# A change to a kernel

A Trainium2 kernel in raw Bass. Each change is traced through the code before it is run; then its result is given, and at the end why.

## The inputs

From the reference program:

~~~python
D_MODEL = 1024
BATCH = 1
SEQ = 512
DEPTH = 1
D_SSM = 512
SSM_GROUP = 16
N_SSM_GROUPS = D_SSM // SSM_GROUP
SSM_STATE = 64
D_ATTN = 512
HEAD_DIM = 64
N_HEADS = D_ATTN // HEAD_DIM
D_MIX = D_SSM + D_ATTN
D_IN = D_SSM + 3 * D_ATTN
MOBA_BLOCK = 256
MOBA_TOPK = 3
Q_CHUNK = 32
N_BUCKETS = 32
MAX_DISTANCE = 128
N_MEM = 256
X_HEADS = 4
X_HEAD_DIM = 128
D_X = X_HEADS * X_HEAD_DIM
D_FF = 2816
CONV_W = 3
EPS = 1e-6
NEG = -1e30
kernel_name = 'hybrid_s5_moba_memxattn_convffn'
~~~

The reference program's inputs, by name, type and shape:

~~~text
x: float32 [1, 512, 1024]
mem: float32 [1, 256, 1024]
norm_mix: float32 [1, 1024]
w_in: float32 [1, 1024, 2048]
attn_qn: float32 [1, 64]
attn_kn: float32 [1, 64]
ssm_lam_re: float32 [1, 32, 64]
ssm_lam_im: float32 [1, 32, 64]
ssm_log_step: float32 [1, 32]
ssm_b_re: float32 [1, 32, 64, 16]
ssm_b_im: float32 [1, 32, 64, 16]
ssm_c_re: float32 [1, 32, 16, 64]
ssm_c_im: float32 [1, 32, 16, 64]
ssm_d: float32 [1, 512]
ssm_w_glu: float32 [1, 512, 512]
ssm_b_glu: float32 [1, 512]
gnorm_ssm: float32 [1, 512]
gnorm_attn: float32 [1, 512]
w_out: float32 [1, 1024, 1024]
rel_bias: float32 [32, 8]
norm_xattn: float32 [1, 1024]
norm_mem: float32 [1, 1024]
x_wq: float32 [1, 1024, 512]
x_wkv: float32 [1, 1024, 1024]
x_wo: float32 [1, 512, 1024]
x_qn: float32 [1, 128]
x_kn: float32 [1, 128]
norm_ffn: float32 [1, 1024]
ffn_w_up: float32 [1, 1024, 5632]
ffn_conv_w: float32 [1, 3, 1, 5632]
ffn_conv_b: float32 [1, 5632]
ffn_w_down: float32 [1, 2816, 1024]
~~~

## The kernel

This version passes the check below. Parts that the changes do not touch are left out, as marked.

~~~python
import math
from contextlib import ExitStack
import numpy as np
import concourse.bass as bass
from concourse import mybir
T = 512
TT = T // 128
D = 1024
KD = D // 128
DS = 512
G, CG, NS = 32, 16, 64
GP = G // 2
H, HD = 8, 64
M = 256
# ... lines 15 to 23 left out
QG = 8
# ... lines 25 to 31 left out
_at = 0
for _n, _k in GAINS:
    COL[_n] = _at
    _at += _k
NG = _at
U_SSM, U_Q, U_K, U_V, U_MK, U_MV = 0, 4, 8, 12, 16, 20
U_GLU, U_OUT, U_XQ, U_XO, U_UP, U_DOWN = 24, 26, 34, 38, 42, 86
U_OA = U_OUT + 4
U_END = U_DOWN + FT
GLU_AT = [8, 10, 12, 14]
SS_AT, MK_ROWS_AT = 19, 2
GELU_A, GELU_B = 0.7978845608028654, 0.044715
SOUT_AT = [(16, 0, 0), (16, 0, 1), (18, 1, 0), (20, 0, 2), (20, 0, 3), (22, 1, 2), (22, 1, 1), (24, 1, 3), (24, 2, 0),
           (26, 2, 2), (26, 2, 1), (28, 2, 3), (28, 3, 0), (30, 3, 1), (30, 3, 2), (30, 3, 3)]
G_ADD_AT = [20, 20, 23, 25, 27, 29]
XO_AT = [5, 6, 7, 8]
SPLIT_AT = {0: 22, 1: 23, 3: 24, 4: 25, 9: 26, 11: 27, 13: 28, 16: 29, 29: 30, 31: 31}
YA_AT = [20, 22, 27]
MAGIC = 12582912.0
TURN1 = 6.28125
TURN2 = round((2 * math.pi - TURN1) * 2 ** 22) / 2 ** 22
# ... lines 53 to 68 left out
def layer(nc, A, out):
# ... lines 70 to 76 left out
    with ctx:
        def sb(name, shape, dt=f32):
# ... lines 79 to 95 left out
        nmx = sb("nmx", [128, 64])
        lsum = sb("lsum", [128, 48])
        rl = sb("rl", [128, TT * H])
        gq = sb("gq", [128, 1])
        pbuf = sb("pbuf", [128, 4, T])
# ... lines 101 to 113 left out
        bias = region(0, H, 512)
        R0 = 4096
        ca = region(R0, 2, 2, QP * (L + 1) * CG)
        kt = region(R0 + 3328, QG, 128)
# ... lines 118 to 128 left out
        ptb = region(R0, 4, 512)
# ... lines 130 to 144 left out
        qk = region(R1 + 2048, TT, 512)
        sg = region(R1 + 2048, 4, 512)
        gffn = region(0, D)
        xbc = qk[:, 2, :]
# ... lines 149 to 154 left out
        qT = region(R2, 4, T)
        kT = region(R2 + 2048, 4, T)
        head_sq = {"q": pbuf, "k": kT}
# ... lines 158 to 199 left out
        ym_ready = sem("ym_ready")
        logit_ready, pv_done = sem("logit_ready"), sem("pv_done")
        rl_ready, rlrow_ready, ya_ready = sem("rl_ready"), sem("rlrow_ready"), sem("ya_ready")
        yasq_ready, yasum_ready = sem("yasq_ready"), sem("yasum_ready")
        qr_ready = sem("qr_ready")
        conv_ready, gate_ready = sem("conv_ready"), sem("gate_ready")
        hff_ready, res_ready = sem("hff_ready"), sem("res_ready")
# ... lines 207 to 212 stand in the diff
            fills[bank] += 1
        def plan():
            use(4, "nmix"); use(5, "lam")
            for b in range(4):
                use(b, f"xa{b}")
            for b in range(4):
                use(4 + b, f"xc{b}")
            use(6, "cr"); use(7, "cm"); use(4, "xb"); use(5, "par"); use(6, "relb")
            for m in range(4):
                use(m, f"u{m}")
            def four(pre):
                for i in range(4):
                    use(6 + i % 2, f"{pre}{i}")
            for p in "qkv":
                for t in range(TT):
                    use(t, f"{p}{t}")
            for q in range(NQ):
                use(4, f"w1r{q}"); use(5, f"w1i{q}"); use(6, f"ka{q}"); use(7, f"kb{q}")
                use(4, f"vr{q}"); use(5, f"vi{q}")
                if q > 0:
# ... lines 233 to 239 stand in the diff
                use(7, f"pv{t}")
            use(5, "rl3"); use(6, "sa")
            use(0, "mk0"); use(1, "mk1"); use(2, "mv0"); use(0, "mv1")
            use(1, "z0"); use(2, "z1"); use(0, "z2"); use(1, "z3")
            use(3, "kx0"); use(4, "kx1")
            for t in range(TT):
                for half in range(2):
                    use((2 * t + half) % 3, f"g{t}{half}")
            for t in range(TT):
                for half in range(2):
                    use((2 * t + half + 2) % 4, f"o{t}{half}")
                    use(4 + (2 * t + half) % 4, f"x2{t}{half}")
            for t in range(TT):
                use(t % 3, f"qx{t}"); use(QXT_BANK[t], f"qxt{t}")
            for s in range(TT * XH):
                use(3 + s % 3, f"xs{s}"); use(6, f"xp{s}")
            for t in range(TT):
                use(7, f"xpv{t}"); use(XO_BANK[t], f"xo{t}")
                for half in range(2):
                    use(W_BANK[2 * t + half], f"w{t}{half}")
            for t in range(TT):
                for half in range(2):
                    use(4 + (2 * t + half) % 4, f"x3{t}{half}")
            for j in range(2 * FT):
                use(j % 4, f"f{j}")
            for b in range(8):
                use(b, f"d{b}")
        plan()
        DONE = {m: f"u{m}" for m in range(4)}
        DONE.update({U_Q + 3: "q3", U_K + 3: "k3", U_V + 3: "v3", U_MK + 3: "mk1", U_MV + 3: "mv1",
# ... lines 270 to 278 left out
        def fill(pe, name, r=0):
            bank, n = uses[name]
            if n > 0:
                pe.wait_ge(bank_free[bank], r + n)
            return pb[bank]
        def filled(ins, name):
            ins.then_inc(bank_full[uses[name][0]], 1)
        def read(eng, name, r=0):
            bank, n = uses[name]
            eng.wait_ge(bank_full[bank], r + (n + 1))
            return pb[bank]
        def drained(ins, name):
            ins.then_inc(bank_free[uses[name][0]], 1)
        def after_drain(eng, name, r=0):
            bank, n = uses[name]
            eng.wait_ge(bank_free[bank], r + (n + 1))
# ... lines 295 to 308 stand in the diff
        def xp_evac(eng, copy, s):
            if s >= 2:
                t, h = (s - 2) // XH, (s - 2) % XH
                if h == XH - 1:
                    read(eng, f"xpv{t}")
                else:
                    eng.wait_ge(pv_done, X_DONE + s - 1 - t)
            drained(copy(ptb[:, s % 2, 0:M], read(eng, f"xp{s}")[:, 0:M]), f"xp{s}")
# ... lines 317 to 382 left out
        def split_hi(act, u, r=0):
# ... lines 384 to 390 left out
            if g is None:
                ins = nc.scalar.activation(w_unit(u, 0), raw_unit(u), ACT.Copy)
            else:
                for k in range(2):
                    ins = nc.scalar.activation(w_unit(u, 0)[:, k, :], raw_unit(u)[:, k, :], ACT.Copy,
                                               scale=gcol[:, g + k:g + k + 1])
            ins.then_inc(hi_done, 1)
        def split_lo(dve, u, r=0):
            dve.wait_ge(hi_done, r * 4 + (u + 1))
            g = unit_gain(u)
            if g is None:
                ins = nc.vector.tensor_tensor(w_unit(u, 1), raw_unit(u), w_unit(u, 0).bitcast(f32), ALU.subtract)
            else:
                for k in range(2):
                    ins = nc.vector.scalar_tensor_tensor(
                        out=w_unit(u, 1)[:, k, :], in0=raw_unit(u)[:, k, :], scalar=gcol[:, g + k:g + k + 1],
                        in1=w_unit(u, 0)[:, k, :].bitcast(f32), op0=ALU.mult, op1=ALU.subtract)
            ins.then_inc(lo_done, 1)
# ... lines 409 to 421 left out
        EVC, at = {}, 0
# ... lines 423 to 447 left out
        def _(sync):
# ... lines 449 to 463 left out
            sync.dma_start(qk[0:NB + 1, 3, 0:384], A["buckets"]).then_inc(relb_in, 16)
# ... lines 465 to 493 left out
            def t_load(q):
# ... lines 495 to 500 left out
                for d in range(L):
                    sync.dma_start(toep[d * CG:(d + 1) * CG, :, (L - 1 - d) * CG:],
                                   kt[0:CG, :, 0:(d + 1) * CG]).then_inc(t_in[q], 16)
# ... lines 504 to 526 left out
            def bias_skew():
# ... lines 528 to 531 left out
                sync.dma_start(bias[:, :, 256:512], skew).then_inc(bias_in, 16)
# ... lines 533 to 551 left out
            for c in range(14, U_UP // 2):
                load_chunk(sync, c)
                if c == U_XQ // 2 + 1:
                    sync.wait_ge(logit_ready, TT * H)
# ... lines 556 to 570 left out
        def _(pool):
            n_step = [0]
            def link(ins):
                n_step[0] += 1
                ins.then_inc(pool_step, 1)
# ... lines 576 to 586 left out
            nc.gpsimd.affine_select(out=ident[:, :], in_=ident[:, :], compare_op=ALU.not_equal,
                                    fill=1.0, base=0, pattern=[[-1, 128]], channel_multiplier=1)\
# ... lines 589 to 711 left out
            def factor_rows(t):
                pool.wait_ge(rl_ready, t + 1)
                nc.gpsimd.tensor_copy(yrow[:, t, :].rearrange("p (h n) -> p h n", h=H),
                                      rl[:, H * t:H * t + H].unsqueeze(2).to_broadcast([128, H, HD]))                    .then_inc(rlrow_ready, 1)
# ... lines 716 to 747 left out
        def _(act):
            n_step = [0]
            def link(ins):
                n_step[0] += 1
                ins.then_inc(act_step, 1)
                act.wait_ge(act_step, n_step[0])
            def A_(o, i, f, **k):
                return nc.scalar.activation(o, i, f, **k)
            def inv_root(name):
# ... lines 757 to 759 left out
                A_(ev(rs, name), rt[:, 0, 0:w], ACT.Exp, scale=-0.5).then_inc(rs_ready, 1)
            def x_half_hi(half, ds):
                for d in ds:
                    p = read(act, f"x{'ac'[half]}{d // 2}")
                    A_(xs[:, 0, d, half * 256:half * 256 + 256], p[:, d % 2 * 256:d % 2 * 256 + 256], ACT.Copy,
                       scale=nmix[:, d:d + 1]).then_inc(act_hi, 1)
# ... lines 766 to 774 left out
            A_(sp[:, 2, :], lam[:, 2 * GP:3 * GP], ACT.Exp).then_inc(stp_ready, 1)
# ... lines 776 to 780 left out
            A_(sp[:, 6, :], sp[:, 3, :], ACT.Exp, scale=float(L)).then_inc(mag_ready, 1)
            act.wait_ge(ang_ready, 1)
            A_(sp[:, 8, :], sp[:, 7, :], ACT.Sin)
            A_(sp[:, 10, :], sp[:, 7, :], ACT.Sin, scale=0.5).then_inc(sin_ready, 1)
# ... lines 785 to 791 left out
            for i, name in enumerate(("cr", "cm")):
                p = read(act, name)
                for half in range(2):
                    rows = slice(half * NS, (half + 1) * NS)
                    src = p[rows, :].rearrange("p (a b c) -> p a b c", b=2, c=CG)[:, :, half, :]
                    ins = A_(cmat[rows, i], src, ACT.Copy)
                    if i == 0:
                        ins = A_(cmat[rows, 2], src, ACT.Copy, scale=-1.0)
                drained(ins, name)
# ... lines 801 to 803 left out
            drained(A_(xbc, read(act, "xb")[:, :], ACT.Copy), "xb")
# ... lines 805 to 807 left out
            drained(A_(ccol[:, :, :], p[:, 64:64 + 176].rearrange("p (a b) -> p a b", a=4), ACT.Copy), "par")
            after_drain(act, "par")
            c = COL["attn_qn"]
            A_(gq[:, :], gcol[:, c:c + 1], ACT.Copy, scale=HD ** -0.5).then_inc(gq_ready, 1)
            p = read(act, "relb")
            drained(A_(yst[0:H, 0:384], p[0:H, 0:384], ACT.Copy), "relb")
            def evac(name, dst, src=lambda p: p[:, :]):
                drained(A_(dst, src(read(act, name)), ACT.Copy), name)
# ... lines 816 to 820 left out
            def kernels_in(q):
                if q >= 1:
                    act.wait_ge(t_in[q - 1], 16 * L)
                for b, n in enumerate("ab"):
# ... lines 825 to 827 left out
                    drained(last, f"k{n}{q}")
            def y_out(q):
                if q >= 1:
                    act.wait_ge(sy_out[q - 1], 16)
                for b, n in enumerate("eo"):
                    drained(A_(yb.rearrange("p (a b k) -> p a b k", b=2, k=NC)[:, :, b, :],
                               read(act, f"y{n}{q}")[:, 0:QP * NC].rearrange("p (a k) -> p a k", a=QP), ACT.Copy),
                            f"y{n}{q}")
            def rows(name, dst, tiles=range(TT)):
                for t in tiles:
                    c = EVC["x"] + t
                    p = read(act, f"{name}{t}")
                    ins = A_(dst[:, t, :], p[:, :], ACT.Copy, scale=rs[:, c:c + 1])
                    if name in head_sq:
                        ins = A_(head_sq[name][:, t, :], p[:, :], ACT.Square, scale=rs[:, c:c + 1])
                    drained(ins, f"{name}{t}")
            def m_hi(i):
                p = read(act, f"m{i}")
                for j in range(2):
                    c = COL["norm_mem"] + 2 * i + j
                    A_(bs[:, 0, i * 512 + j * M:i * 512 + (j + 1) * M], p[:, j * M:(j + 1) * M], ACT.Copy,
                       scale=gcol[:, c:c + 1]).then_inc(act_hi, 1)
            def qt_evac(t):
                p = read(act, f"qt{t}")[:, :].rearrange("p (a b) -> p a b", a=4)
                drained(A_(qT[:, :, t * 128:(t + 1) * 128], p, ACT.Copy, scale=gq[:, 0:1]), f"qt{t}")
            def kt_evac(t):
                c = COL["attn_kn"]
                drained(A_(kT[:, :, t * 128:(t + 1) * 128], read(act, f"kt{t}")[:, :].rearrange("p (a b) -> p a b", a=4),
                           ACT.Copy, scale=gcol[:, c:c + 1]), f"kt{t}")
# ... lines 857 to 865 left out
            A_(ph[:, 1], turn_at[1], ACT.Sin, scale=-2 * math.pi)
            A_(ph[:, 0], turn_at[0], ACT.Sin, scale=-2 * math.pi, bias=quart[:, 0:1]).then_inc(ph_ready, 1)
# ... lines 868 to 872 left out
            rows("q", qk)
# ... lines 874 to 877 left out
            y_out(0)
# ... lines 879 to 887 left out
            y_out(1)
            rows("k", qk, (0, 1))
            split_hi(act, 14)
            weights_in(2)
            rows("k", qk, (2, 3))
# ... lines 893 to 900 left out
            y_out(2)
            weights_in(3)
            split_hi(act, 18)
            rows("v", vrow, (0,))
            kernels_in(3)
            for t in range(1, TT):
                rows("v", vrow, (t,))
                kt_evac(t - 1)
            split_hi(act, 19)
# ... lines 910 to 918 stand in the diff
            def tile_hi(name, dst):
                A_(dst, read(act, name)[:, :].rearrange("p (a n) -> p a n", a=4), ACT.Copy).then_inc(act_hi, 1)
            def ya_square(t):
                act.wait_ge(ym_ready, 4)
                after_drain(act, f"pv{t}")
                if t >= 1:
                    act.wait_ge(yasum_ready, t)
                A_(yasq[:, :, :].rearrange("p a n -> p (a n)"), yrow[:, t, :], ACT.Square).then_inc(yasq_ready, 1)
            def ya_hi(t):
                after_drain(act, f"pv{t}")
                A_(xs[:, 0, 4:8, t * 128:(t + 1) * 128], yrow[:, t, :].rearrange("p (a n) -> p a n", a=4), ACT.Copy)\
                    .then_inc(act_hi, 1)
            def factors_in(t):
                drained(A_(yrow[:, t, :], read(act, f"rl{t}")[:, :], ACT.Copy), f"rl{t}")
            def kx_in(i):
                drained(A_(kxT[:, 2 * i:2 * i + 2, :].rearrange("p h m -> p (h m)"), read(act, f"kx{i}")[:, :],
                           ACT.Copy, scale=gcol[:, COL["x_kn"]:COL["x_kn"] + 1]), f"kx{i}")
# ... lines 936 to 955 stand in the diff
                        factors_in(s // H - 1)
                if s in GLU_AT:
                    m = GLU_AT.index(s)
                    if m == 0:
                        act.wait_ge(hb_ready, 1)
                    drained(A_(sg[:, m, :], read(act, f"z{m}")[:, :], ACT.Tanh, scale=0.5, bias=hbglu[:, m:m + 1]), f"z{m}")
                if s - 2 in GLU_AT:
                    c = GLU_AT.index(s - 2)
                    act.wait_ge(y2_ready, c + 1)
                    g = COL["gnorm_ssm"] + c
                    A_(xs[:, 0, c, :], yT[:, c, :], ACT.Copy, scale=gcol[:, g:g + 1]).then_inc(act_hi, 1)
# ... lines 967 to 976 stand in the diff
                    mem_rows("mv", xv, s // 9)
                if s in YA_AT:
                    ya_square(YA_AT.index(s))
                if s - 1 in YA_AT:
                    ya_hi(YA_AT.index(s - 1))
            kx_in(0)
            kx_in(1)
            split_hi(act, U_OA + 2)
            factors_in(TT - 1)
# ... lines 986 to 1006 left out
            def qx_rows(t):
                c = EVC["x2"] + t
                p = read(act, f"qx{t}")
                A_(qk[:, t, :], p[:, :], ACT.Copy, scale=rs[:, c:c + 1])
                if t >= 2:
                    act.wait_ge(ms_ready, EVN[f"qx{t - 2}"] + 1)
                drained(A_(sqr_x[:, t % 2, :], p[:, :], ACT.Square, scale=rs[:, c:c + 1]), f"qx{t}")
# ... lines 1014 to 1017 left out
            def x_probabilities(s):
# ... lines 1019 to 1023 left out
                act.wait_ge(logit_ready, TT * H + s + 1)
                c = EVC[f"qx{s // XH}"] + s % XH
                link(A_(nmx[:, 48 + s:49 + s], nmx[:, 32 + s:33 + s], ACT.Copy, scale=rs[:, c:c + 1]))
                drained(A_(pbuf[:, s % 2, 0:M], p[:, 0:M], ACT.Exp, scale=rs[:, c:c + 1], bias=nmx[:, 48 + s:49 + s],
                           accum_out=lsum[:, 32 + s:33 + s]), f"xs{s}")
            x_probabilities(0)
            for s in range(TT * XH):
                if s % 2 == 1:
                    xp_evac(act, lambda o, i: A_(o, i, ACT.Copy), s - 1)
# ... lines 1033 to 1038 left out
                if s in XO_AT:
                    split_hi(act, U_XO + XO_AT.index(s))
# ... lines 1041 to 1054 left out
            def up_round(i, first=False, split=None):
                for j in range(4):
# ... lines 1057 to 1060 left out
                    A_(cv[:, j, :], p[:, :], ACT.Identity, scale=tap, bias=shift).then_inc(conv_ready, 1)
# ... lines 1062 to 1085 left out
        def _(dve):
            n_step, n_hi = [0], [0]
            def link(ins):
                n_step[0] += 1
                ins.then_inc(dve_step, 1)
                dve.wait_ge(dve_step, n_step[0])
            V = nc.vector
# ... lines 1093 to 1142 left out
            V.memset(ones[:, :], 1.0).then_inc(ones_ok, 1)
# ... lines 1144 to 1147 left out
            V.memset(relb[NB:NB + 1, :], NEG).then_inc(relb_ok, 1)
            p = read(dve, "nmix")
            drained(V.tensor_copy(nmix[:, :], p[:, 0:KD]), "nmix")
            after_drain(dve, "nmix")
            c = lambda i: sp[:, i, :]
            def x_half_lo(half, ds):
                for d in ds:
# ... lines 1155 to 1158 left out
                    ins = lo_of(p[:, d % 2 * 256:d % 2 * 256 + 256], xs[:, 0, d, at], xs[:, 1, d, at],
                                nmix[:, d:d + 1])
                    if d % 2 == 1:
                        drained(ins, f"x{'ac'[half]}{d // 2}")
# ... lines 1163 to 1190 left out
            drained(V.tensor_copy(lam[:, :], p[:, 0:3 * GP]), "lam")
            after_drain(dve, "lam")
            V.tensor_scalar_min(c(11), lam[:, 0:GP], -1e-4).then_inc(lre_ready, 1)
# ... lines 1194 to 1202 left out
            V.reciprocal(c(12), c(12)).then_inc(den_ready, 1)
# ... lines 1204 to 1233 left out
            def u_evac(m):
                p = read(dve, f"u{m}")
                drained(tt(uT[:, m, :].rearrange("p (i k) -> p i k", i=L), by_step(p[:, :]), by_step(xbc), ALU.mult),
# ... lines 1237 to 1246 left out
            def m_lo(i):
                p = read(dve, f"m{i}")
                dve.wait_ge(act_hi, n_hi[0] + 2)
                for j in range(2):
                    cc = COL["norm_mem"] + 2 * i + j
                    at = slice(i * 512 + j * M, i * 512 + (j + 1) * M)
                    ins = lo_of(p[:, j * M:(j + 1) * M], bs[:, 0, at], bs[:, 1, at], gcol[:, cc:cc + 1])
                drained(ins, f"m{i}")
            def scan(q):
# ... lines 1256 to 1281 left out
                drained(tt(zb[:, 0], r1, dtmp[:, 2], ALU.subtract), f"vr{q}")
                drained(tt(zb[:, 1], i1, dtmp[:, 3], ALU.add), f"vi{q}")
# ... lines 1284 to 1287 left out
            def transposed(pre, dst, gain, scale, tiles=range(TT)):
                for t in tiles:
                    p = read(dve, f"{pre}{t}")
                    drained(ts(dst[:, :, t * 128:(t + 1) * 128], p[:, :].rearrange("p (a b) -> p a b", a=4),
                               gcol[:, COL[gain]:COL[gain] + 1], scale, ALU.mult, ALU.mult), f"{pre}{t}")
# ... lines 1293 to 1295 left out
            head_event("q", qk, range(TT), H, "q")
            split_lo(dve, 10)
            head_rows("q", qk, range(TT), H, HD)
# ... lines 1299 to 1303 left out
            V.tensor_scalar_mul(hbglu[:, :], gcol[:, b:b + 4], 0.5).then_inc(hb_ready, 1)
# ... lines 1305 to 1307 left out
            head_event("k", qk, (0, 1), H, "k", False)
            split_lo(dve, 14)
            head_event("k", qk, (2, 3), H, "k")
# ... lines 1311 to 1315 left out
            head_rows("k", qk, range(TT), H, HD)
# ... lines 1317 to 1320 left out
            V.memset(bias[:, :, 0:256], 0.0).then_inc(far_zero, 1)
# ... lines 1322 to 1326 left out
            def normalise(bank, l0, heads, width, t):
                p = read(dve, bank)
                link(V.reciprocal(rl[:, 0:heads], lsum[:, l0:l0 + heads]))
                drained(tt(yrow[:, t, :].rearrange("p (h n) -> p h n", h=heads),
# ... lines 1331 to 1333 left out
            def tile_lo(name, hi, lo, last=True):
                ins = lo_of(read(dve, name)[:, :].rearrange("p (a n) -> p a n", a=4), hi, lo)
                drained(ins, name)
            def ya_scale(t):
                p = read(dve, f"pv{t}")
                after_drain(dve, f"rl{t}")
                drained(tt(yrow[:, t, :], p[:, :], yrow[:, t, :], ALU.mult), f"pv{t}")
            def ya_lo(t):
                at = slice(t * 128, (t + 1) * 128)
# ... lines 1343 to 1349 stand in the diff
                drained(stt(o, read(dve, name)[:, :], factor, o, ALU.mult, ALU.add), name)
            def g_residual(n):
# ... lines 1352 to 1369 stand in the diff
                if s == SS_AT:
                    drained(V.tensor_copy(ev(sq, "ss"), p[:, 384:384 + TT]), f"pt{SS_AT}")
                    after_drain(dve, f"pt{SS_AT}")
# ... lines 1373 to 1383 stand in the diff
                    dve.wait_ge(cube_tanh, 1)
                    dve.wait_ge(half_ready, 1)
                    by_step = lambda a: a.rearrange("p (i k) -> p i k", i=L)
                    stt(to_tokens(yT[:, 3, :]), by_step(sg[:, 3, :]), 1.0, by_step(sg[:, 2, :]), ALU.add, ALU.mult)\
                        .then_inc(gelu_ready, 1)
                if s in (MK_ROWS_AT, MK_ROWS_AT + 1):
                    t = s - MK_ROWS_AT
                    head_event("mk", mkrow, [t], XH, "mk", t == MT - 1)
                if s == MK_ROWS_AT + 6:
                    head_rows("mk", mkrow, range(MT), XH, XD)
                if s - 3 in GLU_AT:
                    cc = GLU_AT.index(s - 3)
                    g = gcol[:, COL["gnorm_ssm"] + cc:COL["gnorm_ssm"] + cc + 1]
                    lo_of(yT[:, cc, :], xs[:, 0, cc, :], xs[:, 1, cc, :], g).then_inc(ym_ready, 1)
                if s - 1 in YA_AT:
                    ya_lo(YA_AT.index(s - 1))
                if s - 1 in GLU_AT:
                    m = GLU_AT.index(s - 1)
# ... lines 1402 to 1413 left out
            pt_evac(dve, V.tensor_copy, TT * H - 1)
# ... lines 1415 to 1422 left out
            drained(V.tensor_copy(ev(sq, "ya"), p[:, 0:TT]), "sa")
# ... lines 1424 to 1426 left out
            def x_lo(name, t):
                for half in range(2):
                    at = (slice(4 * half, 4 * half + 4), slice(t * 128, (t + 1) * 128))
# ... lines 1430 to 1473 left out
            def row_max(s):
                p = read(dve, f"xs{s}")
                V.tensor_reduce(nmx[:, 32 + s:33 + s], p[:, 0:M], AX.X, ALU.max, negate=True)\
                    .then_inc(logit_ready, 1)
# ... lines 1478 to 1523 left out
            def up_round(i):
                for j in range(4):
# ... lines 1526 to 1531 left out
                    drained(stt(o[:, 2:], p[:, 0:T - 2], tap[0], o[:, 2:], ALU.mult, ALU.add), f"f{j}")
# ... lines 1533 to 1561 left out
        def _(pe):
            def mm(o, l, r, start=True, stop=True):
                return nc.tensor.matmul(o, l, r, start=start, stop=stop)
            def tr(o, i):
                return nc.tensor.transpose(o, i, ident[0:i.shape[0], 0:i.shape[0]])
            def used(ins, u):
                if u in DONE:
                    filled(ins, DONE[u])
                else:
                    ins.then_inc(unit_used, 1)
# ... lines 1572 to 1598 left out
            def proj_tile(u, u0, pre, t):
                rows_tile(u, u0, 4, x_tile, t, TT, f"{pre}{t}")
            def proj(u, u0, pre):
                for t in range(TT):
                    proj_tile(u, u0, pre, t)
            def mk_tile(n):
                rows_tile(U_MK + n // MT, U_MK, 4, m_tile, n % MT, MT, f"mk{n % MT}")
            def mv_tile(n):
                rows_tile(U_MV + n // MT, U_MV, 4, m_tile, n % MT, MT, f"mv{n % MT}")
# ... lines 1608 to 1685 left out
            def weights_in(q):
                pe.wait_ge(w1p_ready, q + 1)
                for i, n in enumerate("ri"):
                    p = fill(pe, f"w1{n}{q}")
                    for g in range(QP):
                        last = tr(p[:, g * 128:(g + 1) * 128], w1p[q][:, i, g * 128:(g + 1) * 128])
                    filled(last, f"w1{n}{q}")
            def kernels_in(q):
                pe.wait_ge(ca_ready, q + 1)
                p = [fill(pe, f"k{n}{q}") for n in "ab"]
                for part in range(2):
                    for a in range(QP):
                        at = slice(a * (L + 1) * CG, a * (L + 1) * CG + L * CG)
                        for b in range(2):
                            rows = slice(b * NS, (b + 1) * NS)
                            last = mm(p[b][32 * a:32 * a + CG, 0:128], bb[rows, part, q * QP + a, :],
                                      ca[rows, q % 2, part, at], part == 0, part == 1)
                            if a == QP - 1 and part == 1:
                                filled(last, f"k{'ab'[b]}{q}")
            def states_in(q):
# ... lines 1706 to 1708 left out
                for i, n in enumerate("ri"):
                    p = fill(pe, f"v{n}{q}")
                    for g in range(QG):
                        rows, gp = slice(g % 2 * NS, g % 2 * NS + NS), g // 2
                        last = mm(p[rows, gp * NC:(gp + 1) * NC],
                                  w1[:, q % 2, i, gp * 128 + g % 2 * NS:gp * 128 + g % 2 * NS + NS],
                                  ub[:, q * QG + g, :])
                    filled(last, f"v{n}{q}")
            def outputs(q):
                pe.wait_ge(t_in[q], 16 * L)
                after_drain(pe, f"vr{q}")
                after_drain(pe, f"vi{q}")
                p = [fill(pe, f"y{n}{q}") for n in "eo"]
                for a in range(QP):
                    for b in range(2):
                        for c in range(2):
                            half = slice(c * 64, c * 64 + 64)
                            mm(p[b][half, a * NC:(a + 1) * NC], toep[:, 2 * a + b, half], ub[:, q * QG + 2 * a + b, :],
                               a == 0, False)
                for a in range(QP):
                    at = (a * (L + 1) + 1) * CG
                    for part in range(2):
                        for c in range(2):
                            half = slice(c * 64, c * 64 + 64)
                            for b in range(2):
                                rows = slice(b * NS, (b + 1) * NS)
                                last = mm(p[b][half, a * NC + 1:(a + 1) * NC],
                                          ca[rows, q % 2, part, at + c * 64:at + c * 64 + 64],
                                          zb[rows, part, a, 0:NC - 1], False, a == QP - 1 and part == 1)
                                if a == QP - 1 and part == 1 and c == 1:
                                    filled(last, f"y{'eo'[b]}{q}")
            def head_transposes(pre, base, src, t):
                pe.wait_ge(xn_ready, base + t + 1)
                p = fill(pe, f"{pre}{t}")
                for a in range(4):
                    last = tr(p[:, a * 128:(a + 1) * 128], src[:, t, a * 128:(a + 1) * 128])
                filled(last, f"{pre}{t}")
            proj(4, U_Q, "q")
            weights_in(0)
            proj(5, U_Q, "q")
            for t in range(TT):
                proj_tile(6, U_Q, "q", t)
                if t == 1:
# ... lines 1752 to 1759 stand in the diff
                if t == 0:
                    states_in(1)
                    kernels_in(1)
# ... lines 1763 to 1770 stand in the diff
                if t == 0:
                    states_in(2)
                    kernels_in(2)
            for t in range(TT):
                proj_tile(13, U_V, "v", t)
                if t != 2:
                    m_transposes(t - t // 3)
            for t in range(TT):
                proj_tile(14, U_V, "v", t)
                if t == 0:
                    m_transposes(3)
                if t == 2:
                    outputs(2)
            weights_in(3)
            for t in range(TT):
                proj_tile(15, U_V, "v", t)
# ... lines 1787 to 1798 stand in the diff
                for a in range(t + 1):
                    for b in range(2):
                        rows = slice(b * HD, (b + 1) * HD)
                        last = mm(p[b][:, a * 128:(a + 1) * 128], qT[rows, j, t * 128:(t + 1) * 128],
# ... lines 1803 to 1808 stand in the diff
                for a in range(tiles):
                    last = tr(p[:, a * 128:(a + 1) * 128], pbuf[:, s % ring, a * 128:(a + 1) * 128])
                if last_of_fill:
# ... lines 1812 to 1819 stand in the diff
                        at = (s % H + b) * HD
                        last = mm(p[b * HD:(b + 1) * HD, j * 128:(j + 1) * 128], vrow[:, a, at:at + HD],
                                  ptb[:, (s + b) % 4, a * 128:(a + 1) * 128], a == 0, a == t)
                if j == H // 2 - 1:
                    filled(last, f"pv{t}")
                else:
                    last.then_inc(pv_done, 1)
            def factors(t):
                pe.wait_ge(rlrow_ready, t + 1)
                p = fill(pe, f"rl{t}")
                for j in range(4):
                    last = tr(p[:, j * 128:(j + 1) * 128], yrow[:, t, j * 128:(j + 1) * 128])
                filled(last, f"rl{t}")
            def x_values(s):
                t, h = s // XH, s % XH
                after_drain(pe, f"xp{s}")
                p = fill(pe, f"xpv{t}") if h == 0 else pb[uses[f"xpv{t}"][0]]
                for a in range(MT):
                    last = mm(p[:, h * XD:(h + 1) * XD], ptb[:, s % 2, a * 128:(a + 1) * 128],
                              xv[:, a, h * XD:(h + 1) * XD], a == 0, a == MT - 1)
                if h == XH - 1:
                    filled(last, f"xpv{t}")
# ... lines 1842 to 1844 left out
            def glu_half(m, half):
                u, at = U_GLU + m // 2, slice(m % 2 * 128, m % 2 * 128 + 128)
                pe.wait_ge(lo_done, u + 1)
                pe.wait_ge(glu_in, 2 + 2 * half)
                p = pb[uses[f"z{m}"][0]] if half else fill(pe, f"z{m}")
                for k in (2 * half, 2 * half + 1):
                    last = mm3(p[:, :], w_unit(u, 0)[:, k, at], w_unit(u, 1)[:, k, at], xs[:, 0, 4 + k, :],
                               xs[:, 1, 4 + k, :], k == 0, k == 3)
                if half == 1:
                    filled(last, f"z{m}")
            def piece(t, u, j, half, units, act_tile, name):
                if t == 0:
                    pe.wait_ge(lo_done, u + 1)
                p = fill(pe, name(t, half)) if j == 0 else pb[uses[name(t, half)][0]]
# ... lines 1859 to 1862 left out
                if j == units - 1:
                    filled(last, name(t, half))
                elif t == TT - 1:
# ... lines 1866 to 1870 left out
            def tile_transposes(name, src):
                p = fill(pe, name)
                for a in range(4):
                    last = tr(p[:, a * 128:(a + 1) * 128], src[:, a * 128:(a + 1) * 128])
                filled(last, name)
            def kx_transposes(i):
                pe.wait_ge(xn_ready, NMK)
                p = fill(pe, f"kx{i}")
                for h in range(2):
                    for t in range(MT):
                        last = tr(p[:, h * M + t * 128:h * M + (t + 1) * 128],
                                  mkrow[:, t, (2 * i + h) * XD:(2 * i + h + 1) * XD])
                filled(last, f"kx{i}")
# ... lines 1884 to 1916 stand in the diff
                prob_transposes("pt", "sc", s + 1, s // H + 1, 4, s + 1 != SS_AT)
                if s + 1 == SS_AT:
                    pe.wait_ge(ones_ok, 1)
                    pe.wait_ge(ysum_ready, 1)
                    p = pb[uses[f"pt{SS_AT}"][0]]
                    for t in range(TT):
                        last = mm(p[:, 384 + t:385 + t], sg[:, 0, t * 128:(t + 1) * 128], ones[:, 0:1])
                    filled(last, f"pt{SS_AT}")
                    values(s - 2)
            kx_transposes(0)
            kx_transposes(1)
            values(TT * H - 2)
            factors(TT - 1)
# ... lines 1930 to 1942 left out
            for t in range(TT):
                if t == 1:
                    pe.wait_ge(yasum_ready, TT)
                    p = fill(pe, "sa")
                    for i in range(TT):
                        last = mm(p[:, i:i + 1], yasum[:, i, :], ones[:, 0:1])
                    filled(last, "sa")
# ... lines 1950 to 1963 left out
            def qx_transposes(t):
                after_drain(pe, f"qx{t}")
                tile_transposes(f"qxt{t}", qk[:, t, :])
            def x_scores(s):
# ... lines 1968 to 1970 left out
                p = fill(pe, f"xs{s}")
                filled(mm(p[:, 0:M], qT[:, h, t * 128:(t + 1) * 128], kxT[:, h, :]), f"xs{s}")
# ... lines 1973 to 2092 left out
~~~

## The check

Each version is built for the chip and then run in the instruction-level simulator with its race detector on. The run must end, and the outputs must be finite and agree with the reference within bounds. A version can fail by a data race, a semaphore race, a deadlock, NaN or inf, wrong values, a read of memory that it has not written, or a refusal by the build. The simulator fills memory that was never written with NaN and refuses most reads of bytes that still belong to an earlier tile. The race detector takes semaphore waits and drains, with what follows from them, as order. Queue order serves between TensorE's matmuls and transposes, except in the row-tile case below; on another engine it does not order a compute instruction's write after an earlier compute instruction's read, whatever the distance. It also counts as data races, when nothing orders them, two engines on one PSUM bank and 32-partition quadrant, reads included; two matmuls from different row tiles of one tiling mode into one bank and quadrant; and two Pool instructions in which different Q7 cores both read or both write the same 16 partitions, the cores being counted from each operand's start partition. A wait on an engine's compute instruction covers its earlier compute instructions. Most reads of SBUF or PSUM bytes last written under another tensor's name are refused, padding included.

## Change 1, to the kernel above

~~~diff
--- before.py
+++ after.py
@@ -207,6 +207,11 @@
         cube_sq, cube_ready, cube_tanh, half_ready = (sem(n) for n in ("cube_sq", "cube_ready", "cube_tanh", "half_ready"))
         D_ORDER = (4, 5, 6, 7, 0, 1, 2, 3)
         QXT_BANK, XO_BANK, W_BANK = (0, 1, 2, 0), (1, 0, 1, 7), (2, 1, 2, 0, 2, 1, 3, 2)
+        JOINED = 2 * H
+        def bank_of(s):
+            return s - s % 4 + s % 2 if s < JOINED else s
+        def col_of(s):
+            return s % 4 // 2 * 256 if s < JOINED else 0
         uses, fills = {}, [0] * 8
         def use(bank, name):
             uses[name] = (bank, fills[bank])
@@ -233,7 +238,8 @@
                     four(("qt", "m", "kt")[q - 1])
                 use(6, f"ye{q}"); use(7, f"yo{q}")
             for s in range(TT * H):
-                use(3 + s % 2, f"sc{s}"); use(5 + s % 2, f"pt{s}")
+                if s >= JOINED or s % 4 < 2:
+                    use(3 + s % 2, f"sc{s}"); use(5 + s % 2, f"pt{s}")
                 if s >= H and s % H == 0:
                     use(5, f"rl{s // H - 1}")
             for t in range(TT):
@@ -295,14 +301,18 @@
         X_DONE = TT * (H // 2 - 1)
         def pt_evac(eng, copy, s):
             if s >= 4:
-                pair = s // 2 - 2
+                pair = s // 2 - (1 if s < JOINED else 2)
                 if pair % 4 == 3:
                     read(eng, f"pv{pair // 4}")
                 else:
                     eng.wait_ge(pv_done, pair + 1 - pair // 4)
             n = (s // H + 1) * 128
             p = read(eng, f"pt{s}")
-            ins = copy(ptb[:, s % 4, 0:n], p[:, 0:n])
+            if s < JOINED:
+                ins = copy(ptb.rearrange("p (c b) k -> p b c k", b=2)[:, s % 2, :, 0:n],
+                           p[:, :].rearrange("p (c k) -> p c k", c=2)[:, :, 0:n])
+            else:
+                ins = copy(ptb[:, s % 4, 0:n], p[:, 0:n])
             if s != SS_AT:
                 drained(ins, f"pt{s}")
             return p
@@ -910,9 +920,10 @@
             kt_evac(TT - 1)
             split_hi(act, 20)
             for q in range(3):
+                if q == 2:
+                    y_out(3)
                 gelu(q)
             split_hi(act, 21)
-            y_out(3)
             def mem_rows(name, dst, t):
                 c = EVC["mem"] + t
                 drained(A_(dst[:, t, :], read(act, f"{name}{t}")[:, :], ACT.Copy, scale=rs[:, c:c + 1]), f"{name}{t}")
@@ -936,20 +947,28 @@
             def probabilities(s):
                 n = (s // H + 1) * 128
                 if s >= 4:
-                    read(act, f"pt{s - 4}")
-                p = read(act, f"sc{s}")
+                    read(act, f"pt{bank_of(s - 4)}")
+                p = read(act, f"sc{bank_of(s)}")
                 act.wait_ge(logit_ready, s + 1)
-                drained(A_(pbuf[:, s % 4, 0:n], p[:, 0:n], ACT.Exp, scale=-1.0, bias=nmx[:, s:s + 1],
-                           accum_out=lsum[:, s:s + 1]), f"sc{s}")
+                ins = A_(pbuf[:, s % 4, 0:n], p[:, col_of(s):col_of(s) + n], ACT.Exp, scale=-1.0, bias=nmx[:, s:s + 1],
+                         accum_out=lsum[:, s:s + 1])
+                if s >= JOINED or s % 4 >= 2:
+                    drained(ins, f"sc{bank_of(s)}")
             act.wait_ge(mem_ready, 1)
             mem_rows("mk", mkrow, 0)
-            probabilities(0)
-            probabilities(1)
+            for s in range(4):
+                probabilities(s)
             mem_rows("mk", mkrow, 1)
             for s in range(TT * H):
-                if s % 2 == 1:
+                if s < JOINED and s % 4 == 3:
+                    pt_evac(act, lambda o, i: A_(o, i, ACT.Copy), s - 3)
+                    for n in range(s + 1, s + (5 if s + 1 < JOINED else 3)):
+                        probabilities(n)
+                    if s == H + 3:
+                        factors_in(0)
+                if s >= JOINED and s % 2 == 1:
                     pt_evac(act, lambda o, i: A_(o, i, ACT.Copy), s - 1)
-                if s % 2 == 1 and s + 1 < TT * H:
+                if s >= JOINED and s % 2 == 1 and s + 1 < TT * H:
                     probabilities(s + 1)
                     probabilities(s + 2)
                     if s > H and s % H == 1:
@@ -967,10 +986,10 @@
                     A_(sg[:, c, :], yT[:, c, :], ACT.Square).then_inc(ysq_ready, 1)
                 if s in SPLIT_AT:
                     split_hi(act, SPLIT_AT[s])
-                if s == 4:
+                if s == 2:
                     act.wait_ge(zz_ready, NQ)
                     A_(sg[:, 3, :], uT[:, 3, :], ACT.Square).then_inc(cube_sq, 1)
-                if s == 5:
+                if s == 3:
                     act.wait_ge(cube_ready, 1)
                     A_(sg[:, 3, :], sg[:, 3, :], ACT.Tanh, scale=GELU_A * GELU_B).then_inc(cube_tanh, 1)
                 if s in (7, 9):
@@ -1343,7 +1362,7 @@
                 lo_of(yrow[:, t, :].rearrange("p (a n) -> p a n", a=4), xs[:, 0, 4:8, at], xs[:, 1, 4:8, at])\
                     .then_inc(ya_ready, 1)
             def inverse_sums(t):
-                after_drain(dve, f"sc{H * t + H - 1}")
+                after_drain(dve, f"sc{bank_of(H * t + H - 1)}")
                 V.reciprocal(rl[:, H * t:H * t + H], lsum[:, H * t:H * t + H]).then_inc(rl_ready, 1)
             def residual(name, t, half, factor=1.0):
                 o = hres[:, t, half * 512:(half + 1) * 512]
@@ -1352,18 +1371,21 @@
                 residual(f"g{n // 2}{n % 2}", n // 2, n % 2, rs[:, EVC["ss"] + n // 2:EVC["ss"] + n // 2 + 1])
             def logits(s):
                 h, n = s % H, (s // H + 1) * 128
-                p = read(dve, f"sc{s}")
-                V.tensor_tensor_reduce(out=p[:, 0:n], in0=p[:, 0:n], in1=bias[:, h, 512 - n:512], scale=-1.0,
+                p = read(dve, f"sc{bank_of(s)}")[:, col_of(s):col_of(s) + n]
+                V.tensor_tensor_reduce(out=p, in0=p, in1=bias[:, h, 512 - n:512], scale=-1.0,
                                        scalar=3.0e38, op0=ALU.add, op1=ALU.min,
                                        accum_out=nmx[:, s:s + 1]).then_inc(logit_ready, 1)
-            logits(0)
-            logits(1)
+            for s in range(4):
+                logits(s)
             split_lo(dve, 21)
             for s in range(TT * H):
-                if s % 2 == 1 and s + 1 < TT * H:
+                if s < JOINED and s % 4 == 3:
+                    for n in range(s + 1, s + (5 if s + 1 < JOINED else 3)):
+                        logits(n)
+                    pt_evac(dve, V.tensor_copy, s - 2)
+                if s >= JOINED and s % 2 == 1 and s + 1 < TT * H:
                     logits(s + 1)
                     logits(s + 2)
-                if s % 2 == 1 and s + 1 < TT * H:
                     p = pt_evac(dve, V.tensor_copy, s)
                 if s >= H and s % H == 0:
                     inverse_sums(s // H - 1)
@@ -1373,11 +1395,11 @@
                     mean_sq("ss")
                     root("ss")
                     dve.wait_ge(h_in, 16 * TT)
-                if s > H and s % H == 2:
+                if s in (H + 4, 2 * H + 2, 3 * H + 2):
                     ya_scale(s // H - 1)
-                if s == 4:
+                if s == 2:
                     skip_in(3)
-                if s == 5:
+                if s == 3:
                     dve.wait_ge(cube_sq, 1)
                     stt(sg[:, 3, :], sg[:, 3, :], 1.0 / GELU_B, uT[:, 3, :], ALU.add, ALU.mult).then_inc(cube_ready, 1)
                     split_lo(dve, U_GLU)
@@ -1752,8 +1774,10 @@
                     states_in(0)
                     kernels_in(0)
             proj(7, U_Q, "q")
-            outputs(0)
-            proj(8, U_K, "k")
+            for t in range(TT):
+                proj_tile(8, U_K, "k", t)
+                if t == 0:
+                    outputs(0)
             weights_in(1)
             for t in range(TT):
                 proj_tile(9, U_K, "k", t)
@@ -1763,8 +1787,10 @@
             for t in range(TT):
                 head_transposes("qt", 0, qk, t)
                 proj_tile(10, U_K, "k", t)
-            outputs(1)
-            proj(11, U_K, "k")
+            for t in range(TT):
+                proj_tile(11, U_K, "k", t)
+                if t == 0:
+                    outputs(1)
             weights_in(2)
             for t in range(TT):
                 proj_tile(12, U_V, "v", t)
@@ -1787,12 +1813,12 @@
                 if t == 0:
                     states_in(3)
                     kernels_in(3)
-                else:
-                    head_transposes("kt", TT, qk, t - 1)
-            mk_tile(0)
-            head_transposes("kt", TT, qk, TT - 1)
-            for n in range(1, 4):
+                elif t >= 2:
+                    head_transposes("kt", TT, qk, t - 2)
+            for n in range(4):
                 mk_tile(n)
+                if n < 2:
+                    head_transposes("kt", TT, qk, n + 2)
             def scores(s):
                 t, j = s // H, s % H // 2
                 p = [fill(pe, f"sc{s + b}") for b in range(2)]
@@ -1803,6 +1829,26 @@
                                   kT[rows, j, a * 128:(a + 1) * 128])
                         if a == t:
                             filled(last, f"sc{s + b}")
+            def scores_joined(s):
+                t, j = s // H, s % H // 2
+                p = [fill(pe, f"sc{s + b}") for b in range(2)]
+                for c in range(2):
+                    for a in range(t + 1):
+                        for b in range(2):
+                            rows, at = slice(b * HD, (b + 1) * HD), c * 256 + a * 128
+                            last = mm(p[b][:, at:at + 128], qT[rows, j + c, t * 128:(t + 1) * 128],
+                                      kT[rows, j + c, a * 128:(a + 1) * 128])
+                            if c == 1 and a == t:
+                                filled(last, f"sc{s + b}")
+            def transposes_joined(s):
+                for b in range(2):
+                    after_drain(pe, f"sc{s + b}")
+                    p = fill(pe, f"pt{s + b}")
+                    for c in range(2):
+                        for a in range(s // H + 1):
+                            at = c * 256 + a * 128
+                            last = tr(p[:, at:at + 128], pbuf[:, 2 * c + b, a * 128:(a + 1) * 128])
+                    filled(last, f"pt{s + b}")
             def prob_transposes(pre, sc, s, tiles, ring, last_of_fill=True):
                 after_drain(pe, f"{sc}{s}")
                 p = fill(pe, f"{pre}{s}")
@@ -1812,8 +1858,8 @@
                     filled(last, f"{pre}{s}")
             def values(s):
                 t, j = s // H, s % H // 2
-                after_drain(pe, f"pt{s}")
-                after_drain(pe, f"pt{s + 1}")
+                after_drain(pe, f"pt{bank_of(s)}")
+                after_drain(pe, f"pt{bank_of(s + 1)}")
                 p = fill(pe, f"pv{t}") if j == 0 else pb[uses[f"pv{t}"][0]]
                 for a in range(t + 1):
                     for b in range(2):
@@ -1884,33 +1930,44 @@
             for t in range(TT):
                 after_drain(pe, f"qt{t}")
                 after_drain(pe, f"kt{t}")
-            scores(0)
+            scores_joined(0)
             outputs(3)
             for n in range(4, 8):
                 mk_tile(n)
             for t in range(TT):
                 after_drain(pe, f"v{t}")
-            for s in range(0, TT * H, 2):
+            for s in range(0, JOINED, 4):
                 if s < H:
-                    mv_tile(s)
-                    mv_tile(s + 1)
-                late = s > H and s % H == 2
-                if s in GLU_AT:
-                    glu_half(GLU_AT.index(s), 0)
-                    if late:
-                        factors(s // H - 1)
-                    if s > GLU_AT[0]:
-                        glu_half(GLU_AT.index(s), 1)
+                    for n in range(s, s + 4):
+                        mv_tile(n)
+                else:
+                    m = (s - H) // 2
+                    glu_half(m, 0)
+                    glu_half(m + 1, 0)
+                    if s == H + 4:
+                        factors(0)
+                    glu_half(m, 1)
+                    glu_half(m + 1, 1)
+                if s >= 4:
+                    values(s - 4)
+                    values(s - 2)
+                if s + 4 < JOINED:
+                    scores_joined(s + 4)
+                else:
+                    scores(s + 4)
+                transposes_joined(s)
+            for s in range(JOINED, TT * H, 2):
+                late = s % H == 2
                 for n, (t, i) in enumerate((t, i) for at, t, i in SOUT_AT if at == s):
                     sout_piece(t, i)
                     if late and n == 0:
                         factors(s // H - 1)
                 if late:
                     scores(s + 2)
-                if s >= 2 and s + 1 != SS_AT:
+                if s == JOINED:
+                    values(s - 4)
+                if s + 1 != SS_AT:
                     values(s - 2)
-                if s == GLU_AT[0]:
-                    glu_half(0, 1)
                 if s + 2 < TT * H and not late:
                     scores(s + 2)
                 prob_transposes("pt", "sc", s, s // H + 1, 4)
~~~

### Trace

1. Hunks in diff order.
- `JOINED = 16`, `bank_of`, `col_of`: pairs s and s+2 share a fill, at columns 0 and 256.
- `plan`: `sc`/`pt` uses exist only for s%4 < 2 below 16 (banks 3/4, 5/6).
- `pt_evac`: new pair number and a two-slot copy into `ptb`.
- `y_out(3)` moves ahead of `gelu(2)`.
- `probabilities` reads the shared bank and drains on the second use. ACT's prologue covers four heads, and its loop goes by fours below 16. `factors_in(0)` moves to s = 11, the cube steps to 2 and 3.
- DVE: `inverse_sums`, `logits`, prologue of four, loop by fours, `ya_scale(0)` at 12, cube steps at 2 and 3.
- PE: `outputs(0)` and `outputs(1)` follow one k tile. `kt` transposes shift by one. `scores_joined`, `transposes_joined`, `values`, and the main loop are rewritten.

2. Fill numbering. Bank 5 has pt8, rl0, pt12 in `plan`. PE fills pt8 in trip 8, then in trip 12 `factors(0)`, then `transposes_joined(12)`. The orders agree. At the seam, rl1 follows pt16 and precedes pt18, and `factors(1)` runs in trip 18 before `prob_transposes` of 18. They agree as well.

3. `ptb` mapping. `p (c b) k -> p b c k` at b = s%2 selects slots 0,2 or 1,3. `transposes_joined` puts `pbuf` slot 2c+b at column 256c, and `probabilities` writes slot s%4 = 2c+b. For t = 1 each half needs exactly 256 columns, so 512 fill the fp32 bank. `values(2)` reads slots 2 and 3. Mapping closes.

4. Is `ptb` overwritten early? `pt_evac(4)`: pair 1, `pv_done` ≥ 2, meaning `values(0)` and `values(2)`. `pt_evac(8)`: pair 3, reads pv0, filled by `values(6)`. `pt_evac(12)`: pair 5, threshold 5, the count after `values(10)` (3 from t=0, 2 from t=1). `pt_evac(16)`: pair 6, threshold 6, after `values(12)`. Slots are free each time.

5. Could the start deadlock? PE issues `scores_joined(0)`, DVE runs `logits(0..3)`, and ACT drains sc0 and sc1 at s = 2 and 3. PE trip 0 then fills sc4/sc5 and transposes 0. DVE s = 3 runs `logits(4..7)` from those fills, before waiting on `cube_sq` (ACT s = 2). ACT s = 3 runs `pt_evac(0)` and four exponentials, then the split of unit 24, then the tanh that DVE awaits. No cycle on the printed lines.

6. Middle trip. PE trip 8 needs z1 on bank 2, so mv0 drained at ACT s = 7. Its inputs, pt4 and scores 8..11, come from trip 4. PE trip 12 needs z2 on bank 0 (mv1, ACT s = 9) and z3 on bank 1 (z0, ACT s = 8). `factors(0)` needs pt8 drained, at the head of ACT s = 11. `values(8)` fills pv1 on bank 7 only after DVE's `ya_scale(0)` at 12, which needs rl0 drained at ACT s = 11. `factors(0)` stands before `values(8)` in the queue, so that chain advances. The producers of `glu_in` are left out. The earlier order already needed them before `scores(10)` on PE.

7. Seam at 16. PE trip 12 issues `scores(16)`, with sc12 and sc13 drained at ACT s = 11. DVE and ACT at s = 15 process 16 and 17. PE trip 16 runs `values(12)`, `values(14)`, `scores(18)`. SS_AT = 19 keeps its own path. Each group is used once.

8. Moved PE blocks. The k tile ahead of `outputs(0)` now needs split 8 before `y_out(0)` can be fed. The ACT lines that split 8 are left out, so that order cannot be read directly. `kt2` now sits behind `mk_tile(0)`, whose bank 0 is freed by `rows("v", vrow, (0,))`, before the evacuations. The `y_out(3)` move depends on hidden `gelu` lines. No failure follows from the printed lines.

9. Who touches bank 3 during the first joined fill? sc0 holds s = 0 at columns 0:128 and s = 2 at 256:384. DVE's prologue is `for s in range(4): logits(s)`. Each call waits only in `read(dve, f"sc{bank_of(s)}")`, on `bank_full[3]` or `bank_full[4]`, which PE meets once. `logits(2)` therefore starts without any wait on ACT. It reads and writes `p`, all 128 partitions of bank 3.
ACT's `probabilities(0)` waits for the same `bank_full` and `act.wait_ge(logit_ready, s + 1)`, which is ≥ 1, met by `logits(0)` alone. It then reads bank 3, columns 0:128.
Does anything order the two? The ACT wait covers `logits(0)`, not the later `logits(2)`. In the other direction, `drained` is issued only for s%4 ≥ 2, and DVE does not wait on it. `mem_rows("mk", mkrow, 0)` before `probabilities(0)` waits for PE's mk0. `mem_ready`'s producer is left out, so the first fill alone might hide an order.

10. The next fill removes that doubt. At s = 3 DVE issues `logits(4..7)` in a row, and `logits(6)` uses bank 3 at column 256. ACT's `probabilities(4)` requires only `logit_ready` ≥ 5 and reads bank 3, while `logits(6)` is increment 7. ACT's own `pt_evac(0)` before it waits only for pt0 (the read of pt0 serves again in `probabilities(4)`). PE fills pt0 from ACT's earlier work and needs nothing of `logits(6)`. So ACT reading and DVE accessing bank 3, all quadrants, are unordered. `logits(7)` against `probabilities(5)` repeats it on bank 4.

11. Do disjoint columns save it? The Trainium skill's PSUM page says a collision is per bank and 32-partition quadrant, whatever the address, ScalarE against VectorE included, and that it corrupts reads or drops writes. The check counts it as a data race. The former layout gave each s its own fill, so a bank passed once from DVE to ACT per fill, and this overlap could not arise.

12. Weighing. The mapping, fill counts and seam hold, and no deadlock follows from what is printed. The shared score bank lets DVE work on its second half while ACT exponentiates its first, with no semaphore between them. That recurs in every joined group, from the first onward. The forecast is a data race by PSUM bank conflict on banks 3 and 4.

Verdict before the run: it fails with a data race (chance of passing: 4 in 100).

### Result

The version failed with a data race.

~~~text
PsumBankConflict: PSUM bank conflict (core 0): Activation READ(pb3) and the earlier DVE WRITE(pb3) both use PSUM bank 3, partitions 0-31, and nothing orders them: the earlier instruction is DVE instruction #214 and engine Activation is only synchronized with DVE instructions through #211.
Prior Instruction I-2069 : DVE TENSOR_TENSOR_REDUCE_ADD_MIN wait:S[bank_full3]>=6 out=[dt.float32@pb3_set+256:[[512, 128], [1, 128]], dt.float32@nmx_set+2:[[64, 128], [1, 1]]] in=[dt.float32@pb3_set+256:[[512, 128], [1, 128]], dt.float32@F_set+1408:[[26752, 128], [1, 128]], 300000000000000000000000000000000000000, -1] isa_opcode=174 verify=True op_name=TENSOR_TENSOR_REDUCE_ADD_MIN rd1_en=True subdim=0 shape=CustomDveShape.TTSS imm2=0.0 row=1 perf_max=0 stateful=False 
Current Instruction I-918 : ACT Activation wait:S[logit_ready]>=1 out=[dt.float32@pbuf_set:[[2048, 128], [1, 128]], dt.float32@lsum_set:[[48, 128], [1, 1]]] in=[dt.float32@pb3_set:[[512, 128], [1, 128]], dt.float32@nmx_set:[[64, 128], [1, 1]], -1, 0] func=ActivationFunctionType.Exp 
~~~

## Trying a fix

Step 9 found this fault, and step 10 its recurrence. DVE #214 writes `nmx` column 2, so it is `logits(2)`; I-918 is `probabilities(0)`, whose `logit_ready` ≥ 1 reaches only #211. The first reader of each joined bank must count both logits, hence `s + 3`.

~~~diff
--- before.py
+++ after.py
@@ -950,5 +950,5 @@
                     read(act, f"pt{bank_of(s - 4)}")
                 p = read(act, f"sc{bank_of(s)}")
-                act.wait_ge(logit_ready, s + 1)
+                act.wait_ge(logit_ready, s + 3 if s < JOINED and s % 4 < 2 else s + 1)
                 ins = A_(pbuf[:, s % 4, 0:n], p[:, col_of(s):col_of(s) + n], ACT.Exp, scale=-1.0, bias=nmx[:, s:s + 1],
                          accum_out=lsum[:, s:s + 1])
~~~

Heads s and s+2 share a bank, and `logits(s + 2)` is increment s+3, so both DVE accesses finish before ACT reads. The later head already waits for s+3. DVE issues all four logits of a group before waiting for its exponentials, so no cycle appears. The next fill still waits for ACT's drain. The remaining risk is a second fault in left-out lines around the moved `y_out(3)`, cube steps or PE blocks. Chance of passing: 76 in 100.

The patched version failed with a data race.

~~~text
RaceCondition: Single-core race (core 0)
WRITE(F) without proper synchronization with prior op WRITE(F) which is DVE instruction #221, but this WRITE is only synchronized with DVE instructions through #220.
Prior Instruction I-2079 : DVE TensorTensor wait:S[bank_free0]>=6 out=[dt.float32@F_set+20096:[[26752, 128], [1, 512]]] in=[dt.float32@F_set+8192:[[26752, 128], [1, 512]], dt.float32@F_set+8192:[[26752, 128], [1, 512]]] op=AluOpType.mult  update:S[dve_step]++1
Current Instruction I-937 : ACT Activation wait:S[zz_ready]>=4 out=[dt.float32@F_set+20096:[[26752, 128], [1, 512]]] in=[dt.float32@F_set+18048:[[26752, 128], [1, 512]], 0, 1, 0] func=ActivationFunctionType.Square  update:S[cube_sq]++1
~~~

### A second try, on top of the first

The first fault is gone; another that it hid now shows. DVE #221 writes F+20096 from F+8192 squared, after `bank_free0` ≥ 6, mk0's drain. It is likely the square of `head_event("mk", mkrow, [0])` at `MK_ROWS_AT = 2`. ACT's I-937 writes `sg[:, 3, :]` there after `zz_ready` ≥ 4, reaching only #220, likely in `skip_in(3)`. At s = 2, `skip_in(3)` precedes that head event. At s = 3 the cube's DVE block precedes the event of mk1, likely with the same scratch. The steps moved from 4 and 5 set this off. A repair must put the cube after both events, on both engines. Restoring steps 4 and 5 does that without moving `MK_ROWS_AT`, which left-out lines may use; every joined group stays.

~~~diff
--- before.py
+++ after.py
@@ -987,8 +987,8 @@
                 if s in SPLIT_AT:
                     split_hi(act, SPLIT_AT[s])
-                if s == 2:
+                if s == 4:
                     act.wait_ge(zz_ready, NQ)
                     A_(sg[:, 3, :], uT[:, 3, :], ACT.Square).then_inc(cube_sq, 1)
-                if s == 3:
+                if s == 5:
                     act.wait_ge(cube_ready, 1)
                     A_(sg[:, 3, :], sg[:, 3, :], ACT.Tanh, scale=GELU_A * GELU_B).then_inc(cube_tanh, 1)
@@ -1398,7 +1398,7 @@
                 if s in (H + 4, 2 * H + 2, 3 * H + 2):
                     ya_scale(s // H - 1)
-                if s == 2:
+                if s == 4:
                     skip_in(3)
-                if s == 3:
+                if s == 5:
                     dve.wait_ge(cube_sq, 1)
                     stt(sg[:, 3, :], sg[:, 3, :], 1.0 / GELU_B, uT[:, 3, :], ALU.add, ALU.mult).then_inc(cube_ready, 1)
~~~

Both mk events now stand before `skip_in(3)` on DVE, so the wait for `zz_ready` should cover their scratch writes. The cube's four steps keep the order of the passing version and end at s = 5, before the group at s = 7. PE trip 4 uses none of their results; trip 8 does, and scores 8 to 11 are issued before it. No new cycle appears. A further hidden race around `y_out(3)` or the moved PE blocks remains possible. Chance of passing: 75 in 100.

The patched version passed the check.

The pass confirms both repairs together: waiting for both `logits` on a bank, and the cube back at steps 4 and 5. It was not run on a chip. The patch cures both faults but gives up the earlier cube. The second cause rests in part on left-out lines: the bodies of `head_event` and `skip_in` are not printed, so that #221 is the square of the first `mk` event, and that the second event uses the same scratch, are inferences. Its "A repair must put the cube after both events" is too strong: another scratch would remove the conflict, and added waits could supply the order. The first try's "must count both logits" is too strong as well: DVE could instead wait for ACT's first read before its second `logits` on the bank. No run tested the cube hunk alone.

## Why change 1 failed

The rule is in the check's text and on the Trainium skill's PSUM page: two engines may not use one bank and quadrant together, even at different columns. Before the change each head had a fill of its own, so the drain and the next fill separated the engines.

A chip could be harmed when the two accesses overlap in time: for ScalarE against VectorE, the page reports `PSUM_COLLISION` and mostly wrong data in colliding reads, which here are ACT's read and the read side of DVE's in-place `logits`. The page says that a write colliding only with a read landed intact.

The second fault falls under another rule: a wait on an engine's compute instruction covers its earlier compute instructions, not a later write to the same SBUF bytes. Before the change `skip_in(3)` stood at s = 4, after the `head_event` calls for `mk` at s = 2 and 3. Moved to s = 2, it came before both, so the order that its place gave to the scratch writes, as inferred above, was lost.

The trace in hindsight. Steps 9 to 11 decided the first fault. The recount holds: `logits(6)` is increment 7 against a wait for 5, `pt_evac(12)` has pair 5 and threshold 5, and `pt_evac(16)` has pair 6 and threshold 6.

Step 9 left open whether the unprinted producer of `mem_ready` orders the first fill. The first message settles it, since the reported pair is in that fill. The overlap in later groups and on bank 4 follows from the same lines, but the message reports only this one pair.

The second fault was missed. Step 1 lists the cube's move and step 5 checks it for deadlock, but no step asks what else writes `sg[:, 3, :]` around s = 2 and 3.

Steps 6 and 8 rested partly on left-out lines (the producers of `glu_in`, the ACT split of unit 8, `gelu`). The patched version keeps the moves of `outputs(0)`, `outputs(1)`, the `kt` transposes and `y_out(3)`, and passes the simulator.

To carry over. When a change packs two work items into one PSUM bank, check that every access of one engine to that bank and quadrant is ordered, one way or the other, against every access of the other engine, whatever the columns. A per-item counter sized for one item per bank falls short where the producer goes on to the second item without waiting for the consumer. When a change also moves steps in a loop, check shared scratch: a wait that covered another write only because the signalling step came after it can stop covering it.
